# A change to a kernel

A Trainium2 kernel in raw Bass for eight cores. Each change is traced through the code before it is run; then its result is given, and at the end why.

## The reference

~~~python
import math
import jax, jax.numpy as jnp
from jax import lax
import numpy as np
D_MODEL = 1024
BATCH = 32
SEQ = 2048
DEPTH = 4
GRID_W = 64
ROPE_THETA = 10000.0
Q_BLOCK = 128
EPS = 1e-6
MLA_HEADS = 16
MLA_NOPE = 64
MLA_ROPE = 32
MLA_QK = MLA_NOPE + MLA_ROPE
MLA_V = 64
Q_LORA = 384
KV_LORA = 256
GQA_HEADS = 16
GQA_KV_HEADS = 4
GQA_GROUP = GQA_HEADS // GQA_KV_HEADS
GQA_HD = D_MODEL // GQA_HEADS
D_FF = ((8 * D_MODEL + 3 * 256 - 1) // (3 * 256)) * 256
N_MIXERS = 2
N_MLA_LAYERS = (DEPTH + 1) // 2
N_GQA_LAYERS = DEPTH // 2
kernel_name = "interleaved_mla_gqa_axial_swiglu_encoder"
def rmsnorm(x, g):
    xf = x.astype(jnp.float32)
    y = xf * lax.rsqrt(jnp.mean(xf * xf, axis=-1, keepdims=True) + EPS)
    return (y * g.astype(jnp.float32)).astype(x.dtype)
def grid_positions(seq_len):
    rows = seq_len // GRID_W
    row = jnp.repeat(jnp.arange(rows, dtype=jnp.int32), GRID_W)
    col = jnp.tile(jnp.arange(GRID_W, dtype=jnp.int32), rows)
    return row, col
def rope_table(pos, dim):
    inv = ROPE_THETA ** (-jnp.arange(0, dim, 2, dtype=jnp.float32) / dim)
    ang = pos.astype(jnp.float32)[:, None] * inv[None, :]
    return jnp.cos(ang), jnp.sin(ang)
def axial_tables(row, col, rot_dim):
    half = rot_dim // 2
    cr, sr = rope_table(row, half)
    cc, sc = rope_table(col, half)
    return (cr, sr, cc, sc)
def rope_1d(x, cos, sin):
    d2 = x.shape[-1] // 2
    x1, x2 = x[..., :d2], x[..., d2:]
    c = cos[:, None, :]
    s = sin[:, None, :]
    return jnp.concatenate([x1 * c - x2 * s, x2 * c + x1 * s], axis=-1)
def axial_rope(x, tabs):
    cr, sr, cc, sc = tabs
    half = x.shape[-1] // 2
    xf = x.astype(jnp.float32)
    out = jnp.concatenate([rope_1d(xf[..., :half], cr, sr),
                           rope_1d(xf[..., half:], cc, sc)], axis=-1)
    return out.astype(x.dtype)
def blocked_attention(q, k, v, scale):
    B, S, HKV, G, Dk = q.shape
    nb = S // Q_BLOCK
    qb = q.reshape(B, nb, Q_BLOCK, HKV, G, Dk).transpose(1, 0, 2, 3, 4, 5)
    def one_block(q_blk):
        s = jnp.einsum('bqkgd,bskd->bkgqs', q_blk, k,
                       preferred_element_type=jnp.float32) * scale
        p = jax.nn.softmax(s, axis=-1).astype(v.dtype)
        return jnp.einsum('bkgqs,bskd->bqkgd', p, v)
    out = lax.map(one_block, qb)
    Dv = v.shape[-1]
    return out.transpose(1, 0, 2, 3, 4, 5).reshape(B, S, HKV * G, Dv)
def mla_mixer(h, w_in, q_lora_norm, w_uq, kv_lora_norm, w_ukv, q_norm, k_norm, w_o, tabs):
    B, S, _ = h.shape
    lat = h @ w_in
    c_q = rmsnorm(lat[..., :Q_LORA], q_lora_norm)
    c_kv = rmsnorm(lat[..., Q_LORA:Q_LORA + KV_LORA], kv_lora_norm)
    k_r = lat[..., Q_LORA + KV_LORA:][:, :, None, :]
    q = (c_q @ w_uq).reshape(B, S, MLA_HEADS, MLA_QK)
    kv = (c_kv @ w_ukv).reshape(B, S, MLA_HEADS, MLA_NOPE + MLA_V)
    k_nope, v = kv[..., :MLA_NOPE], kv[..., MLA_NOPE:]
    q_nope = rmsnorm(q[..., :MLA_NOPE], q_norm[:MLA_NOPE])
    q_rope = axial_rope(rmsnorm(q[..., MLA_NOPE:], q_norm[MLA_NOPE:]), tabs)
    k_nope = rmsnorm(k_nope, k_norm[:MLA_NOPE])
    k_rope = axial_rope(rmsnorm(k_r, k_norm[MLA_NOPE:]), tabs)
    k_rope = jnp.broadcast_to(k_rope, (B, S, MLA_HEADS, MLA_ROPE))
    q_full = jnp.concatenate([q_nope, q_rope], axis=-1)[:, :, :, None, :]
    k_full = jnp.concatenate([k_nope, k_rope], axis=-1)
    o = blocked_attention(q_full, k_full, v, MLA_QK ** -0.5)
    return o.reshape(B, S, MLA_HEADS * MLA_V) @ w_o
def gqa_mixer(h, w_qkv, q_norm, k_norm, w_o, tabs):
    B, S, _ = h.shape
    qkv = h @ w_qkv
    nq = GQA_HEADS * GQA_HD
    nk = GQA_KV_HEADS * GQA_HD
    q = qkv[..., :nq].reshape(B, S, GQA_HEADS, GQA_HD)
    k = qkv[..., nq:nq + nk].reshape(B, S, GQA_KV_HEADS, GQA_HD)
    v = qkv[..., nq + nk:].reshape(B, S, GQA_KV_HEADS, GQA_HD)
    q = axial_rope(rmsnorm(q, q_norm), tabs)
    k = axial_rope(rmsnorm(k, k_norm), tabs)
    q = q.reshape(B, S, GQA_KV_HEADS, GQA_GROUP, GQA_HD)
    o = blocked_attention(q, k, v, GQA_HD ** -0.5)
    return o.reshape(B, S, GQA_HEADS * GQA_HD) @ w_o
def swiglu(h, w_gate_up, w_down):
    gu = h @ w_gate_up
    g, u = gu[..., :D_FF], gu[..., D_FF:]
    return (jax.nn.silu(g) * u) @ w_down
def setup_inputs(seed: int = 0) -> dict:
    key = jax.random.key(seed)
    ks = jax.random.split(key, 20)
    def w(k, shape, fan_in):
        return jax.random.normal(k, shape, jnp.float32) * (fan_in ** -0.5)
    def gain(k, shape):
        return 1.0 + 0.02 * jax.random.normal(k, shape, jnp.float32)
    LA, LB, L = N_MLA_LAYERS, N_GQA_LAYERS, DEPTH
    return {
        "x": jax.random.normal(ks[0], (BATCH, SEQ, D_MODEL), jnp.float32),
        "mla_norm": gain(ks[1], (LA, D_MODEL)),
        "mla_w_in": w(ks[2], (LA, D_MODEL, Q_LORA + KV_LORA + MLA_ROPE), D_MODEL),
        "mla_q_lora_norm": gain(ks[3], (LA, Q_LORA)),
        "mla_w_uq": w(ks[4], (LA, Q_LORA, MLA_HEADS * MLA_QK), Q_LORA),
        "mla_kv_lora_norm": gain(ks[5], (LA, KV_LORA)),
        "mla_w_ukv": w(ks[6], (LA, KV_LORA, MLA_HEADS * (MLA_NOPE + MLA_V)), KV_LORA),
        "mla_q_norm": gain(ks[7], (LA, MLA_QK)),
        "mla_k_norm": gain(ks[8], (LA, MLA_QK)),
        "mla_w_o": w(ks[9], (LA, MLA_HEADS * MLA_V, D_MODEL), MLA_HEADS * MLA_V),
        "gqa_norm": gain(ks[10], (LB, D_MODEL)),
        "gqa_w_qkv": w(ks[11], (LB, D_MODEL, (GQA_HEADS + 2 * GQA_KV_HEADS) * GQA_HD), D_MODEL),
        "gqa_q_norm": gain(ks[12], (LB, GQA_HD)),
        "gqa_k_norm": gain(ks[13], (LB, GQA_HD)),
        "gqa_w_o": w(ks[14], (LB, GQA_HEADS * GQA_HD, D_MODEL), GQA_HEADS * GQA_HD),
        "ffn_norm": gain(ks[15], (L, D_MODEL)),
        "ffn_w_gate_up": w(ks[16], (L, D_MODEL, 2 * D_FF), D_MODEL),
        "ffn_w_down": w(ks[17], (L, D_FF, D_MODEL), D_FF),
    }
def reference(x, mla_norm, mla_w_in, mla_q_lora_norm, mla_w_uq, mla_kv_lora_norm,
              mla_w_ukv, mla_q_norm, mla_k_norm, mla_w_o, gqa_norm, gqa_w_qkv,
              gqa_q_norm, gqa_k_norm, gqa_w_o, ffn_norm, ffn_w_gate_up, ffn_w_down):
    S = x.shape[1]
    row, col = grid_positions(S)
    mla_tabs = axial_tables(row, col, MLA_ROPE)
    gqa_tabs = axial_tables(row, col, GQA_HD)
    for i in range(DEPTH):
        j = i // N_MIXERS
        if i % N_MIXERS == 0:
            h = rmsnorm(x, mla_norm[j])
            x = x + mla_mixer(h, mla_w_in[j], mla_q_lora_norm[j], mla_w_uq[j],
                              mla_kv_lora_norm[j], mla_w_ukv[j], mla_q_norm[j],
                              mla_k_norm[j], mla_w_o[j], mla_tabs)
        else:
            h = rmsnorm(x, gqa_norm[j])
            x = x + gqa_mixer(h, gqa_w_qkv[j], gqa_q_norm[j], gqa_k_norm[j],
                              gqa_w_o[j], gqa_tabs)
        h = rmsnorm(x, ffn_norm[i])
        x = x + swiglu(h, ffn_w_gate_up[i], ffn_w_down[i])
    return x
~~~

## The kernel

This version passes the check below. Parts that the changes do not touch are left out, as marked.

~~~python
import numpy as np
import ml_dtypes
from contextlib import ExitStack
from itertools import chain
import concourse.bass as bass
import concourse.mybir as mybir
from concourse.bass_utils import run_bass_kernel_spmd
F32 = mybir.dt.float32
BF16 = mybir.dt.bfloat16
ALU = mybir.AluOpType
AF = mybir.ActivationFunctionType
D = 1024
S = 2048
NCORE = 8
DFF = 2816
NJ = DFF // 128
EPS = 1e-6
DEPTH = 4
EH = [0, 1, 2, 3, 8, 9, 10, 11]
OH = [4, 5, 6, 7, 12, 13, 14, 15]
M_IN = 0
M_KR = M_IN + 5 * 1024
M_ROPE = M_KR + 768
M_WO = M_ROPE + 4 * 2176
M_END = M_WO + 8 * 1024
G_K = 0
G_V = G_K + 2 * 1024
G_Q = G_V + 2 * 1024
G_WO = G_Q + 8 * 1024
G_END = G_WO + 8 * 1024
ATT_END = max(M_END, G_END)
FFN_GU = ATT_END
FFN_DN = FFN_GU + NJ * 2048
XL = FFN_DN + 8 * NJ * 128
def pair_off(p):
    return M_ROPE + (p // 2) * 2176 + 384 + (p % 2) * 896
def _pcols():
    off = 0
    cols = {}
# ... lines 40 to 51 left out
PCOL, NPAR = _pcols()
# ... lines 53 to 94 left out
def _host_layout(inp):
    wb = np.zeros((DEPTH, 128, XL), np.float32)
    par = np.zeros((128, NPAR), np.float32)
    def kc_slab(w, cols):
        k = w.shape[0] // 128
        return w[:, cols].reshape(k, 128, len(cols)).transpose(1, 0, 2).reshape(128, -1)
    def put(i, off, a):
        wb[i, :, off:off + a.shape[1]] = a
    ar = np.arange
    for i in range(DEPTH):
        j = i // 2
        if i % 2 == 0:
# ... lines 107 to 128 left out
            par[:, PCOL[("mla_qn", j)]] = np.tile(inp["mla_q_norm"][j][:64], 2)
            par[:, PCOL[("mla_qr", j)]] = np.tile(inp["mla_q_norm"][j][64:96], 4)
            par[:, PCOL[("mla_kn", j)]] = np.tile(inp["mla_k_norm"][j][:64], 2)
            par[64:96, PCOL[("mla_kr", j)]] = inp["mla_k_norm"][j][64:96]
        else:
# ... lines 134 to 144 left out
            par[:, PCOL[("gqa_q", j)]] = np.tile(inp["gqa_q_norm"][j], 2)
            par[:, PCOL[("gqa_k", j)]] = np.tile(inp["gqa_k_norm"][j], 2)
# ... lines 147 to 157 left out
    def __init__(self, name, excl=False):
        self.name = name
        self.w = None
        self.r = {}
        self.excl = excl
ENGS = ("pe", "act", "dve", "pool", "sp")
LIMIT = 16000
class Plan:
    def __init__(self):
        self.ops = {e: [] for e in ENGS}
        self.cnt = {e: 0 for e in ENGS}
        self.gen = {e: 0 for e in ENGS}
        self.waited = {e: {} for e in ENGS}
        self.dcnt = {}
        self.inckeys = []
        self._incset = set()
    def _addkey(self, k):
        if k not in self._incset:
            self._incset.add(k)
            self.inckeys.append(k)
# ... lines 178 to 218 left out
    def _mark(self, tk, reads, writes):
# ... lines 220 to 229 left out
        for b in writes:
            b.w = tk
            b.r = {}
    def op(self, eng, fn, reads=(), writes=(), signal=True):
        if any(b.excl for b in reads):
            writes = list(writes) + [b for b in reads if b.excl]
            reads = [b for b in reads if not b.excl]
        waits = self._need(eng, self._collect(reads, writes))
        if signal:
# ... lines 239 to 244 left out
            self._addkey(key)
            self.ops[eng].append((waits, fn, key, 1))
        else:
            g, c = self.gen[eng], self.cnt[eng]
# ... lines 249 to 251 left out
            tk = (("e", eng, g), c + 1)
            self.ops[eng].append((waits, fn, None, 0))
        self._mark(tk, reads, writes)
        return tk
    def dma(self, q, fn, semid, reads=(), writes=()):
        waits = self._need(q, self._collect(reads, writes))
        key = ("d", semid)
        self.dcnt[key] = self.dcnt.get(key, 0) + 16
        tk = (key, self.dcnt[key])
        self._addkey(key)
        self.ops[q].append((waits, fn, key, 16))
        self._mark(tk, reads, writes)
        return tk
    def last_tickets(self):
        tks = []
        for e in ("pe", "act", "dve", "pool"):
            if self.gen[e] > 0 or self.cnt[e] > 0:
                tks.append((("e", e, self.gen[e]), self.cnt[e]))
        return tks
    def barrier(self, extra=()):
        tks = self.last_tickets() + list(extra)
        for e in ENGS:
            waits = self._need(e, tks)
            if waits:
                self.ops[e].append((waits, None, None, 0))
    def wait_only(self, eng, tks):
        waits = self._need(eng, tks)
        if waits:
            self.ops[eng].append((waits, None, None, 0))
LAYERS = (0, 1, 2, 3)
MAIN_COST = {0: 2999.0, 1: 2768.0}
FILL_COST = 2112.0
class Banks:
    def __init__(self, items):
        self.free = list(items)
    def get(self):
        return self.free.pop(0)
    def put(self, b):
        self.free.append(b)
class WStream:
    def __init__(self, slots, bufs, fetch, pieces):
        self.slots = slots
        self.bufs = bufs
        self.fetch = fetch
        self.pieces = pieces
        self.n = len(slots)
        self.head = 0
        self.started = False
    def start(self):
        self.started = True
        for i in range(min(self.n, len(self.pieces))):
            self.fetch(i % self.n, self.pieces[i])
    def take(self):
        if not self.started:
            self.start()
        i = self.head
        self.head += 1
        return i
    def slot(self, i):
        return self.slots[i % self.n], self.bufs[i % self.n]
    def done(self, i):
        if i + self.n < len(self.pieces):
            self.fetch(i % self.n, self.pieces[i + self.n])
END = object()
def merge(gens):
    st = [[g, 0.0, w, None] for (g, w) in gens if g is not None]
    while st:
        st.sort(key=lambda s: s[1] / s[2])
        for s in st:
            if s[3] is not None:
                if not s[3]():
                    continue
                s[3] = None
            v = next(s[0], END)
            if v is END:
                st.remove(s)
            elif callable(v):
                s[3] = v
            else:
                s[1] += v or 0.0
            break
        else:
            raise RuntimeError("both streams wait")
def adv(g, n):
    for _ in range(n):
        v = next(g, END)
        if callable(v):
            yield v
            next(g, END)
def build_nc(n_seq=4, layers=LAYERS):
    nc = bass.Bass("TRN2", target_bir_lowering=False)
    xin = nc.dram_tensor("xT", [n_seq, D, S], F32, kind="ExternalInput").ap()
    wfp = nc.dram_tensor("wblob", [DEPTH, 128, XL], F32, kind="ExternalInput").ap()
    par_d = nc.dram_tensor("params", [128, NPAR], F32, kind="ExternalInput").ap()
    cm_d = nc.dram_tensor("cmat", [128, 640], BF16, kind="ExternalInput").ap()
    tab_d = nc.dram_tensor("tabs", [2, 4, 128, 1024], BF16, kind="ExternalInput").ap()
    wbf = nc.dram_tensor("wbf", [DEPTH, 128, XL], BF16, kind="Internal").ap()
    xres = nc.dram_tensor("xres", [n_seq, D, S], F32, kind="Internal").ap()
    yout = nc.dram_tensor("yT", [n_seq, D, S], F32, kind="ExternalOutput").ap()
    P = Plan()
    with ExitStack() as es:
        def sb(name, shape, dt):
            return es.enter_context(nc.sbuf_tensor(name, shape, dt))
        def ps(name, shape):
            return es.enter_context(nc.psum_tensor(name, shape, F32))
        NT = 72
        R = sb("R_sb", [128, NT * 512], BF16)
        V = sb("V_sb", [128, 2 * 16 * 192], BF16)
        XN = sb("XN_sb", [128, 8 * 512], F32)
        XRF = sb("XRF_sb", [128, 3 * 512], F32)
        HF = sb("HF_sb", [128, 8 * 512], BF16)
        ACTT = sb("ACT_sb", [128, NJ * 512], BF16)
        FW = sb("FW_sb", [128, 6 * 1408], BF16)
        AW = sb("AW_sb", [128, 4 * 1024], BF16)
        TAB = sb("TAB_sb", [128, 2 * 1024], BF16)
        PTT = sb("PT_sb", [128, 3 * 1024], BF16)
        CM = sb("CM_sb", [128, 640], BF16)
        PAR = sb("PAR_sb", [128, NPAR], F32)
        GS = sb("GS_sb", [128, 3 * 512], F32)
        SG = sb("SG_sb", [128, 3 * 512], F32)
        RSF = sb("RSF_sb", [128, 512], F32)
        RST = sb("RST_sb", [128, 2 * 512], F32)
        RQ = sb("RQ_sb", [128, 4 * 512], BF16)
        SQA = sb("SQA_sb", [128, 512], F32)
        SQN = sb("SQN_sb", [128, 512], BF16)
        SQT = sb("SQ_sb", [128, 2 * 512], BF16)
        QGT = sb("QG_sb", [128, 2 * 512], BF16)
        TA = sb("TA_sb", [128, 512], F32)
        TB = sb("TB_sb", [128, 512], F32)
        RDEN = sb("RDEN_sb", [128, 512], F32)
        psS = [ps("psS0", [128, 1024]), ps("psS1", [128, 1024])]
        psX = [ps(f"psX{i}", [128, 512]) for i in range(4)]
        def cols(t, i, n=512):
            return t[:, i * n:(i + 1) * n]
        tb_ = [Buf(f"t{i}") for i in range(NT)]
        vb = [[Buf(f"v{i}_{t}") for t in range(4)] for i in range(2)]
        xnb = [Buf(f"xn{i}") for i in range(8)]
        xrfb = [Buf(f"xrf{i}") for i in range(3)]
        hfb = [Buf(f"hf{i}") for i in range(8)]
# ... lines 391 to 394 left out
        ptb = [Buf(f"pt{i}") for i in range(3)]
        gsb = [Buf(f"gs{i}") for i in range(3)]
        sgb = [Buf(f"sg{i}") for i in range(3)]
        rsfb, tab_, tbb, rdb = Buf("rsf"), Buf("ta"), Buf("tb"), Buf("rden")
# ... lines 399 to 404 left out
        bS = [[Buf(f"S{i}{h}", True) for h in range(2)] for i in range(2)]
        xd = {(s_, kc, tt): Buf(f"xd{s_}_{kc}_{tt}") for s_ in range(n_seq) for kc in range(8) for tt in range(4)}
        wreg = {}
        SB = Banks([(psS[i][:, h * 512:(h + 1) * 512], bS[i][h]) for i in range(2) for h in range(2)])
        XB = Banks([(psX[i][:, :], Buf(f"X{i}", True)) for i in range(4)])
        def tile(i, r0=0, r1=128):
            return R[r0:r1, i * 512:(i + 1) * 512]
        def vview(p):
            return V[:, p * 3072:(p + 1) * 3072].rearrange("p (a c b) -> p a c b", c=3, b=64)
        ones_ap = CM[:, C_ONES:C_ONES + 128]
        def pcol(name, idx, k=0, R_=128, r0=0):
            c = PCOL[(name, idx)] + k
            return PAR[r0:R_, c:c + 1]
        def mm(out, lhsT, rhs, start, stop, reads, writes, signal):
            P.op("pe", lambda e: e.matmul(out, lhsT=lhsT, rhs=rhs, start=start, stop=stop), reads, writes, signal)
        def act(out, in_, func, reads, writes, scale=1.0, bias=0.0):
            P.op("act", lambda e: e.activation(out=out, in_=in_, func=func, bias=bias, scale=scale), reads, writes)
        def tt_(eng, out, in0, in1, op, reads, writes):
            P.op(eng, lambda e: e.tensor_tensor(out=out, in0=in0, in1=in1, op=op), reads, writes)
        def ts_(eng, out, in0, scalar, op, reads, writes):
            P.op(eng, lambda e: e.tensor_scalar(out=out, in0=in0, scalar1=scalar, scalar2=None, op0=op), reads, writes)
        def stt_(eng, out, in0, scalar, in1, reads, writes):
            P.op(eng, lambda e: e.scalar_tensor_tensor(out=out, in0=in0, scalar=scalar, in1=in1, op0=ALU.mult, op1=ALU.mult), reads, writes)
        def copy_(eng, out, in_, reads, writes):
            P.op(eng, lambda e: e.tensor_copy(out=out, in_=in_), reads, writes)
        def dma(q, out, in_, semid, reads, writes):
            P.dma(q, lambda e: e.dma_start(out=out, in_=in_), semid, reads, writes)
        def memset_(eng, out, v, writes):
            P.op(eng, lambda e: e.memset(out, v), [], writes)
        dma("sp", CM[:], cm_d, "cm", [], [cmb])
        dma("sp", PAR[:], par_d, "par", [], [parb])
        CH = 4096
        casts = []
        for li in layers:
# ... lines 439 to 442 left out
            for (rname, c0, c1) in regs + [("gu", FFN_GU, FFN_DN), ("dn", FFN_DN, XL)]:
# ... lines 444 to 448 left out
                rb.w = (("d", f"cast{li}{rname}"), 16 * len(spans))
        def cast_next(n=1):
            for _ in range(n):
                if casts:
                    li, rname, (c0, c1) = casts.pop(0)
                    if P.cnt["pe"]:
                        P.wait_only("pool", [(("e", "pe", P.gen["pe"]), P.cnt["pe"])])
                    dma("pool", wbf[li, :, c0:c1], wfp[li, :, c0:c1], f"cast{li}{rname}", [], [])
        cast_next(sum(1 for c in casts if c[0] == layers[0] and c[1] in ("in", "pair", "wo")))
        memset_("dve", V[:], 1.0, vb[0] + vb[1])
        stages = [(p * 2 + s_, li) for p in range(n_seq // 2) for li in layers for s_ in range(2)]
        last_li = layers[-1]
        fpieces, apieces = [], []
        for (sq_, li) in stages:
# ... lines 463 to 482 left out
        def fetch_into(sbt, width, bufs, name):
            def fetch(s_, piece):
                li, rn, off, n = piece
                dma("sp", sbt[:, s_ * width: s_ * width + n], wbf[li, :, off:off + n], f"{name}{s_}", [wreg[(li, rn)]], [bufs[s_]])
            return fetch
        fw = WStream([FW[:, i * 1408:(i + 1) * 1408] for i in range(6)], fwb, fetch_into(FW, 1408, fwb, "fw"), fpieces)
        aw = WStream([AW[:, i * 1024:(i + 1) * 1024] for i in range(4)], awb, fetch_into(AW, 1024, awb, "aw"), apieces)
        tok = set()
        lock = [False]
        def norm_gen(gname, gi, src, sq_, tt, need, hap, hbufs, rs, rsb, banks):
            yield lambda: not lock[0] and (need is None or need in tok)
            lock[0] = True
            for kc in range(8):
                dma("sp", cols(XN, kc), src[sq_, kc * 128:(kc + 1) * 128, tt * 512:(tt + 1) * 512], f"xn{kc}", [xd[(sq_, kc, tt)]], [xnb[kc]])
            yield None
            for kc in range(8):
                act(hap(kc), cols(XN, kc), AF.Square, [xnb[kc]], [hbufs[kc]])
                if kc:
                    src0, sb0 = (hap(0), hbufs[0]) if kc == 1 else (SQA[:], sqab)
                    dst0, db0 = (SQN[:], sqnb) if kc == 7 else (SQA[:], sqab)
                    tt_("pool", dst0, src0, hap(kc), ALU.add, [sb0, hbufs[kc]], [db0])
                yield None
            b = banks.get()
            mm(b[0], ones_ap, SQN[:], True, True, [sqnb, cmb], [b[1]], True)
            act(rs, b[0], AF.Ln, [b[1]], [rsb], scale=1.0 / D, bias=EPS)
            act(rs, rs, AF.Exp, [rsb], [rsb], scale=-0.5)
            banks.put(b)
            yield None
            for kc in range(8):
                stt_("dve", hap(kc), cols(XN, kc), pcol(gname, gi, kc), rs, [xnb[kc], rsb, parb], [hbufs[kc]])
                if kc == 7:
                    lock[0] = False
                yield None
        def h_tiles(k, tt):
            if stages[k][1] % 2 == 0:
                return [40 + c for c in range(8)] if tt == 0 else [c * 4 + tt - 1 for c in range(8)]
            if tt == 1:
                return [c * 4 + 2 for c in range(8)]
            base = (48, 0, 64, 56)[tt]
            return [base + c for c in range(8)]
        def main_norm(k, tt):
            sq_, li = stages[k]
            gname = "mla_norm" if li % 2 == 0 else "gqa_norm"
            first = li == layers[0]
            need = None if first else ("f", sq_, layers[layers.index(li) - 1], tt)
            ht = h_tiles(k, tt)
            return norm_gen(gname, li // 2, xin if first else xres, sq_, tt, need,
                            lambda kc: tile(ht[kc]), [tb_[i] for i in ht], RDEN[:], rdb, XB)
        class NormPipe:
            def __init__(self, k):
                self.n = 0
                self.gen = chain.from_iterable(main_norm(k, tt) for tt in range(4))
            def adv(self, n):
                for _ in range(n):
                    v = next(self.gen, END)
                    if callable(v):
                        yield v
                        next(self.gen, END)
                    self.n += 1
            def upto(self, n):
                if n > self.n:
                    yield from self.adv(n - self.n)
        pipes = {}
        def pipe(k):
            if k not in pipes and k < len(stages):
                pipes[k] = NormPipe(k)
            return pipes.get(k)
        def ffn_norm(k, tt):
            sq_, li = stages[k]
            return norm_gen("ffn_norm", li, xres, sq_, tt, ("a", sq_, li, tt),
                            lambda kc: cols(HF, kc), hfb, RSF[:], rsfb, XB)
        def ffn_stage(k):
            sq_, li = stages[k]
            last = li == last_li
            dst = yout if last else xres
            if k == 0:
                g = ffn_norm(0, 0)
                while True:
                    v = next(g, END)
                    if v is END:
                        break
                    yield v if callable(v) else 1.0
            def load_x(m, t):
                r = m % 3
                dma("sp", cols(XRF, r), xres[sq_, m * 128:(m + 1) * 128, t * 512:(t + 1) * 512], f"xrf{r}", [xd[(sq_, m, t)]], [xrfb[r]])
            pend = []
            def tick(n):
                for e_ in pend:
                    e_[0] -= n
                while pend and pend[0][0] <= 0:
                    pend.pop(0)[1]()
            def sig1(s_):
                act(cols(SG, s_), cols(GS, s_), AF.Exp, [gsb[s_]], [sgb[s_]], scale=-1.0)
            def sig2(s_):
                act(cols(SG, s_), cols(SG, s_), AF.Ln, [sgb[s_]], [sgb[s_]], bias=1.0)
                act(cols(SG, s_), cols(SG, s_), AF.Exp, [sgb[s_]], [sgb[s_]], scale=-1.0)
            def gmul(j, s_):
                tt_("pool", cols(ACTT, j), cols(GS, s_), cols(SG, s_), ALU.mult, [gsb[s_], sgb[s_]], [actb[j]])
            for t in range(4):
# ... lines 582 to 637 left out
                tok.add(("f", sq_, li, t))
        def cast_hook(k, u, kp):
            if kp != 4:
                return
            if k < 2:
                if u % (3 - k) == 0:
                    lim = layers[0] if k == 0 else layers[min(1, len(layers) - 1)]
                    if casts and casts[0][0] <= lim:
                        cast_next()
            elif u % 4 == 0 and casts and casts[0][0] <= layers[min(1 + k // 2, len(layers) - 1)]:
                cast_next()
        tabn = [0]
        def load_tab(kind, tt):
            r = tabn[0] % 2
            tabn[0] += 1
            dma("sp", cols(TAB, r, 1024), tab_d[kind, tt], f"tab{r}", [], [tabb[r]])
            return r
        def rope_tail(Rn, l, r, rot_ap, bones_ap, banks, outs):
            b2, b3 = banks.get(), banks.get()
            mm(b2[0][0:Rn, :], bones_ap, cols(SQT, l)[0:Rn, :], True, True, [sqb[l], cmb], [b2[1]], True)
            mm(b3[0][0:Rn, :], rot_ap, cols(QGT, l)[0:Rn, :], True, True, [qgb[l], cmb], [b3[1]], True)
            rs = cols(RST, l)
            act(rs[0:Rn, :], b2[0][0:Rn, :], AF.Ln, [b2[1]], [rstb[l]], bias=EPS)
            act(rs[0:Rn, :], rs[0:Rn, :], AF.Exp, [rstb[l]], [rstb[l]], scale=-0.5)
            tab = cols(TAB, r, 1024)
            tt_("dve", TA[0:Rn, :], cols(QGT, l)[0:Rn, :], tab[0:Rn, 0:512], ALU.mult, [qgb[l], tabb[r]], [tab_])
            tt_("dve", TB[0:Rn, :], b3[0][0:Rn, :], tab[0:Rn, 512:1024], ALU.mult, [b3[1], tabb[r]], [tbb])
            tt_("dve", TA[0:Rn, :], TA[0:Rn, :], TB[0:Rn, :], ALU.add, [tab_, tbb], [tab_])
            for (oap, obufs, r0, r1) in outs:
                tt_("dve", oap, TA[r0:r1, :], rs[r0:r1, :], ALU.mult, [tab_, rstb[l]], obufs)
            banks.put(b2)
            banks.put(b3)
        deferred = []
        def push_norm(bank, o0, oap, obufs, on_dve):
            d0 = 64 - o0
            rd = RDEN[o0:o0 + 64, :]
# ... lines 674 to 681 left out
            def fin():
                tt_("dve", oap, bank[0][o0:o0 + 64, :], rd, ALU.mult, [bank[1], rdb], obufs)
                XB.put(bank)
            deferred.append(fin)
        def attention(units, hook, scale, on_dve=False):
            n = len(units) * 8
            def qk(i):
                u = units[i // 8]
                s_ = i % 2
                for hh in range(2):
                    kt = 2 * (i % 8) + hh
                    k_ap, k_b = u["k"](kt)
                    q_ap, q_b = u["q"]
                    mm(psS[s_][:, hh * 512:(hh + 1) * 512], k_ap, q_ap, True, True, [k_b, q_b], [bS[s_][hh]], hh == 1)
                act(cols(PTT, i % 3, 1024), psS[s_][:, :], AF.Exp, [bS[s_][0], bS[s_][1]], [ptb[i % 3]], scale=scale)
            qk(0)
            yield 2.0
            ob = None
            for i in range(n + 1):
                if i + 1 < n:
                    qk(i + 1)
                    yield 2.0
                if i < n:
                    c = hook(i // 8, i % 8)
                    if c:
                        yield c
                if i:
                    u = units[(i - 1) // 8]
                    kp = (i - 1) % 8
                    if kp == 0:
                        ob = XB.get()
                    for hh in range(2):
                        kt = 2 * kp + hh
                        v_ap, v_b = u["v"](kt)
                        mm(ob[0], v_ap, cols(PTT, (i - 1) % 3, 1024)[:, hh * 512:(hh + 1) * 512], kt == 0, kt == 15, [ptb[(i - 1) % 3], v_b], [ob[1]], hh == 1)
                    for _ in range(2):
                        if deferred:
                            deferred.pop(0)()
                    if kp == 7:
                        push_norm(ob, u["o0"], u["out"][0], u["out"][1], on_dve)
                    yield 2.0
            while deferred:
                deferred.pop(0)()
        def wo_tile(m):
            return 32 + 2 * m if m < 4 else 48 + 2 * m
        def load_wo(li, m):
            base = wo_tile(m)
            off = (M_WO if li % 2 == 0 else G_WO) + m * 1024
            dma("sp", R[:, base * 512:base * 512 + 1024], wbf[li, :, off:off + 1024], f"wo{m}", [wreg[(li, "wo")]], [tb_[base], tb_[base + 1]])
        def wo_phase(k, otile):
            sq_, li = stages[k]
            nxt = pipe(k + 1)
            nsched = {0: 2, 1: 2, 2: 2, 3: 2, 6: 1, 8: 2, 9: 2, 10: 2, 11: 2, 29: 1, 30: 4, 31: 4}
            base2 = 40 if nxt is not None and stages[k + 1][1] % 2 == 1 else 48
            first = li == layers[0]
            src = xin if first else xres
            def xslot(g):
                r = g % 8
                i = 64 + 2 * r if r < 4 else base2 + 2 * (r - 4)
                return r, R[:, i * 512:(i + 2) * 512].bitcast(F32), [tb_[i], tb_[i + 1]]
            def load_x(g):
                tt, m = g // 8, g % 8
                r, xap, xb_ = xslot(g)
                dma("sp", xap, src[sq_, m * 128:(m + 1) * 128, tt * 512:(tt + 1) * 512], f"xrm{r}", [xd[(sq_, m, tt)]], xb_)
            for g in range(4):
                load_x(g)
            if nxt is not None:
                yield from nxt.adv(1)
            for g in range(32):
                tt, m = g // 8, g % 8
                if g + 4 < 32:
                    load_x(g + 4)
                wt = wo_tile(m)
                w = R[:, wt * 512:wt * 512 + 1024]
                b = SB.get()
                for c in range(8):
                    mm(b[0], w[:, c * 128:(c + 1) * 128], tile(otile(c, tt)), c == 0, c == 7, [tb_[wt], tb_[wt + 1], tb_[otile(c, tt)]], [b[1]], c == 7)
                    if c == 3:
                        yield 4.0
                r, xap, xb_ = xslot(g)
                tt_("dve", xap, xap, b[0], ALU.add, xb_ + [b[1]], xb_)
                SB.put(b)
                dma("sp", xres[sq_, m * 128:(m + 1) * 128, tt * 512:(tt + 1) * 512], xap, f"xsm{r}", xb_, [xd[(sq_, m, tt)]])
                if m == 7:
                    tok.add(("a", sq_, li, tt))
                if nxt is not None:
                    yield from nxt.adv(nsched.get(g, 0))
                yield 4.0
        def mla_stage(k):
# ... lines 771 to 774 left out
            def LAT(t, c):
                return 48 + 5 * t + c
# ... lines 777 to 781 left out
                def proj(b, nrow, wn):
                    pi = aw.take()
                    w, wbuf = aw.slot(pi)
                    for kc in range(8):
                        mm(b[0][0:nrow, :], w[:, kc * nrow:(kc + 1) * nrow], tile(ht[kc]), kc == 0, kc == 7, [wbuf, tb_[ht[kc]]], [b[1]], kc == 7)
                    aw.done(pi)
                def stat(c0, c1, l, width):
                    bs = XB.get()
                    for c in range(c0, c1):
                        mm(bs[0], ones_ap, tile(c * 4 + 3), c == c0, c == c1 - 1, [tb_[c * 4 + 3], cmb], [bs[1]], c == c1 - 1)
                    act(cols(RST, l), bs[0], AF.Ln, [bs[1]], [rstb[l]], scale=1.0 / width, bias=EPS)
                    act(cols(RST, l), cols(RST, l), AF.Exp, [rstb[l]], [rstb[l]], scale=-0.5)
                    XB.put(bs)
# ... lines 795 to 825 left out
            def piece(key):
                if key not in pidx:
                    pidx[key] = aw.take()
                return aw.slot(pidx[key])
            def pair(p):
                return piece(("p", p))
            qtab = {}
            def qproj(wk, o, qc, gname):
                w, wbuf = piece(wk)
                b = XB.get()
                for kc in range(3):
                    mm(b[0], w[:, o + kc * 128:o + kc * 128 + 128], tile(LAT(qc, kc)), kc == 0, kc == 2, [wbuf, tb_[LAT(qc, kc)]], [b[1]], kc == 2)
                act(cols(SQT, 0), b[0], AF.Square, [b[1]], [sqb[0]])
                ts_("dve", cols(QGT, 0), b[0], pcol(gname, j), ALU.mult, [b[1], parb], [qgb[0]])
                XB.put(b)
                return 3.0
            def r1(q, qc):
                qtab[0] = load_tab(0, qc)
                return qproj(("r", q), 0, qc, "mla_qr")
            def r2(q, qc):
                rope_tail(128, 0, qtab[0], CM[:, C_R32:C_R32 + 128], CM[:, C_B32:C_B32 + 128], XB,
                          [(cols(RQ, qc), [rqb[qc]], 0, 128)])
                if qc == 3:
                    aw.done(pidx[("r", q)])
                return 2.0
            def qtile(g, eo):
                return 68 + 2 * (g % 2) + eo
            def n1(g):
                return qproj(("p", g // 4), 0, g % 4, "mla_qn")
# ... lines 855 to 868 left out
            def qcopy(g):
                for eo in range(2):
                    hq = (2 * (g // 4) + eo) % 4
                    ti = qtile(g, eo)
                    copy_("dve", tile(ti, 64, 96), cols(RQ, g % 4)[32 * hq:32 * hq + 32, :], [rqb[g % 4]], [tb_[ti]])
            def k1(p, t):
                w, wbuf = pair(p)
                b = XB.get()
                for kc in range(2):
                    o = 384 + kc * 128
                    mm(b[0], w[:, o:o + 128], tile(LAT(t, 3 + kc)), kc == 0, kc == 1, [wbuf, tb_[LAT(t, 3 + kc)]], [b[1]], kc == 1)
                copy_("dve", cols(QGT, 1), b[0], [b[1]], [qgb[1]])
                XB.put(b)
                tt_("pool", cols(SQT, 1), cols(QGT, 1), cols(QGT, 1), ALU.mult, [qgb[1]], [sqb[1]])
                return 2.0
# ... lines 884 to 896 left out
            def vg(p, g):
                w, wbuf = pair(p)
                b = XB.get()
                for i in range(4):
                    for kc in range(2):
                        lt = LAT(g, 3 + kc)
                        mm(b[0][:, i * 128:(i + 1) * 128], tile(lt)[:, i * 128:(i + 1) * 128], w[:, 640 + kc * 128:768 + kc * 128],
                           kc == 0, kc == 1, [wbuf, tb_[lt]], [b[1]], i == 3 and kc == 1)
                copy_("dve", vview(p % 2)[:, 4 * g:4 * g + 4, 0:3:2, :], b[0].rearrange("p (a c b) -> p a c b", c=2, b=64), [b[1]], [vb[p % 2][g]])
                XB.put(b)
                return 4.0
# ... lines 908 to 910 left out
            while lane_a or lane_b or lane_c:
# ... lines 912 to 914 left out
                yield 8.0
            def mk_unit(u):
                g, eo = u // 2, u % 2
                p, qc = g // 4, g % 4
                h = 2 * p + eo
                qt = qtile(g, eo)
                vt = V[:, (p % 2) * 3072:(p % 2 + 1) * 3072]
                o0 = eo * 64
                return dict(
                    k=lambda kt: (tile(32 + 4 * (h % 4) + kt // 4, 0, 96)[:, (kt % 4) * 128:(kt % 4 + 1) * 128], tb_[32 + 4 * (h % 4) + kt // 4]),
                    q=(tile(qt, 0, 96), tb_[qt]),
                    v=lambda kt: (vt[:, kt * 192 + o0: kt * 192 + o0 + 128], vb[p % 2][kt // 4]),
                    o0=o0,
                    out=(tile(p * 4 + qc, o0, o0 + 64), [tb_[p * 4 + qc]]),
                )
            def hook(u, kp):
                c = 0.0
                cast_hook(k, u, kp)
                if kp == 0 and 56 <= u < 60:
                    load_wo(li, u - 56)
                elif kp in (2, 4, 6) and u == 62 or (u == 63 and kp == 0):
                    load_wo(li, 4 + (kp // 2 - 1 if u == 62 else 3))
                g, eo = u // 2, u % 2
                p, v = u // 8, u % 8
                if v == 0 and kp == 0 and p < 7:
                    if p % 2 == 1:
                        piece(("r", (p + 1) // 2))
                    pair(p + 1)
                if g + 1 < 32 and eo == 0:
                    if kp == 1:
                        c += n1(g + 1)
                    elif kp == 5:
                        c += n2(g + 1)
                if eo == 1 and kp in (1, 5):
                    rj = None
                    if p == 0 and v // 2 < 3:
                        rj = (0, v // 2 + 1)
                    elif p % 2 == 1 and p < 7:
                        rj = ((p + 1) // 2, v // 2)
                    if rj is not None:
                        c += (r1 if kp == 1 else r2)(*rj)
                if g + 1 < 32 and eo == 1 and kp == 6:
                    qcopy(g + 1)
                if p + 1 < 8:
                    if v < 4 and kp == 2:
                        c += k1(p + 1, v)
                    elif v < 4 and kp == 6:
                        c += k2(p + 1, v)
                    elif v >= 4 and kp == 3:
                        c += vg(p + 1, v - 4)
                return c
            yield from attention([mk_unit(u) for u in range(64)], hook, 96 ** -0.5, k == 0)
            yield from wo_phase(k, lambda c, tt: c * 4 + tt)
        def gqa_stage(k):
            sq_, li = stages[k]
            j = li // 2
            for s_ in range(4):
                r0 = 64 if s_ % 2 == 0 else 0
                memset_("dve", R[r0:r0 + 64, (32 + 4 * s_) * 512:(36 + 4 * s_) * 512], 0.0, [tb_[32 + 4 * s_ + i] for i in range(4)])
            nxt = pipe(k)
            yield from nxt.upto(27)
            for t in range(4):
                yield from nxt.upto(18 * (t + 1))
                ht = h_tiles(k, t)
                rtab = load_tab(1, t)
                def c1(l, gname):
                    pi = aw.take()
                    w, wbuf = aw.slot(pi)
                    b = SB.get()
                    for kc in range(8):
                        mm(b[0], w[:, kc * 128:(kc + 1) * 128], tile(ht[kc]), kc == 0, kc == 7, [wbuf, tb_[ht[kc]]], [b[1]], kc == 7)
                    aw.done(pi)
                    act(cols(SQT, l), b[0], AF.Square, [b[1]], [sqb[l]])
                    g_ap, qg = pcol(gname, j), cols(QGT, l)
                    P.op("act", lambda e: e.activation(out=qg, in_=b[0], func=AF.Identity, bias=0.0, scale=g_ap), [b[1], parb], [qgb[l]])
                    SB.put(b)
                def c2(l, outs):
                    rope_tail(128, l, rtab, CM[:, C_R128:C_R128 + 128], CM[:, C_B128:C_B128 + 128], SB, outs)
                def kouts(p):
                    return [(tile(32 + 4 * (2 * p + eo) + t, eo * 64, eo * 64 + 64), [tb_[32 + 4 * (2 * p + eo) + t]], eo * 64, eo * 64 + 64) for eo in range(2)]
                outs = [kouts(0), kouts(1)] + [[(tile(c * 4 + t), [tb_[c * 4 + t]], 0, 128)] for c in range(8)]
                for n in range(11):
                    if n < 10:
                        if n == 2:
                            pv = [aw.take(), aw.take()]
                            for i2 in range(2):
                                b = SB.get()
                                for i in range(2):
                                    i4 = i2 * 2 + i
# ... lines 1004 to 1015 left out
                        c1(n % 2, "gqa_k" if n < 2 else "gqa_q")
                        yield 8.0
                    if n >= 1:
                        c2((n - 1) % 2, outs[n - 1])
                        yield from nxt.adv({1: 1, 2: 2, 3: 2, 4: 2, 5: 2, 6: 1, 7: 2, 8: 2, 9: 2, 10: 2}[n])
                        yield 2.0
            def mk_unit(c, eo, qc):
                p = c // 4
                sl = 2 * p + eo
                o0 = eo * 64
                vt = V[:, p * 3072:(p + 1) * 3072]
                ti = c * 4 + qc
                return dict(
                    k=lambda kt: (tile(32 + 4 * sl + kt // 4)[:, (kt % 4) * 128:(kt % 4 + 1) * 128], tb_[32 + 4 * sl + kt // 4]),
                    q=(tile(ti), tb_[ti]),
                    v=lambda kt: (vt[:, kt * 192 + o0: kt * 192 + o0 + 128], vb[p][kt // 4]),
                    o0=o0,
                    out=(tile(ti, o0, o0 + 64), [tb_[ti]]),
                )
            units = [mk_unit(c, eo, qc) for c in range(8) for eo in range(2) for qc in range(4)]
            def hook(u, kp):
                cast_hook(k, u, kp)
                if kp == 0 and 40 <= u < 48:
                    load_wo(li, u - 40)
                return 0.0
            yield from attention(units, hook, 64 ** -0.5)
            yield from wo_phase(k, lambda c, tt: c * 4 + tt)
        P.barrier([(("d", "cm"), 16), (("d", "par"), 16)])
        ns = len(stages)
        for k in range(ns + 1):
            gens = []
            if k < ns:
                li = stages[k][1]
                gens.append(((mla_stage if li % 2 == 0 else gqa_stage)(k), MAIN_COST[li % 2]))
            if k > 0:
                gens.append((ffn_stage(k - 1), FILL_COST))
            merge(gens)
        P.wait_only("sp", [(("d", f"xsf{r}"), P.dcnt[("d", f"xsf{r}")]) for r in range(3)])
        sems = {}
        for k in P.inckeys:
            sems[k] = es.enter_context(nc.semaphore("s_" + "_".join(str(t) for t in k)))
        with nc.Block() as block:
            def replay(e, ops):
                for (waits, fn, inc, amt) in ops:
                    for (k, v) in waits:
                        e.wait_ge(sems[k], v)
                    if fn is not None:
                        ins = fn(e)
                        if inc is not None:
                            ins.then_inc(sems[inc], amt)
            @block.sync
            def _(e):
                replay(e, P.ops["sp"])
            @block.tensor
            def _(e):
                replay(e, P.ops["pe"])
            @block.scalar
            def _(e):
                replay(e, P.ops["act"])
            @block.vector
            def _(e):
                replay(e, P.ops["dve"])
            @block.gpsimd
            def _(e):
                replay(e, P.ops["pool"])
    return nc, P
_CONSTS = None
def kernel(**inputs):
# ... lines 1084 to 1087 left out
    if _CONSTS is None:
        _CONSTS = _host_consts()
# ... lines 1090 to 1098 left out
    outs = [np.asarray(r["yT"]).transpose(0, 2, 1) for r in res.results]
    return np.ascontiguousarray(np.concatenate(outs, axis=0)).astype(np.float32, copy=False)
~~~

## The check

Each version is built for the chip and then run in the instruction-level simulator with its race detector on. The run must end, and the outputs must be finite and agree with the reference within bounds. A version can fail by a data race, a semaphore race, a deadlock, NaN or inf, wrong values, a read of memory that it has not written, or a refusal by the build. The simulator fills memory that was never written with NaN and refuses most reads of bytes that still belong to an earlier tile.

## Change 1, to the kernel above

~~~diff
--- before.py
+++ after.py
@@ -489,8 +489,8 @@
         aw = WStream([AW[:, i * 1024:(i + 1) * 1024] for i in range(4)], awb, fetch_into(AW, 1024, awb, "aw"), apieces)
         tok = set()
         lock = [False]
-        def norm_gen(gname, gi, src, sq_, tt, need, hap, hbufs, rs, rsb, banks):
-            yield lambda: not lock[0] and (need is None or need in tok)
+        def norm_gen(gname, gi, src, sq_, tt, need, hap, hbufs, rs, rsb, banks, done=None):
+            yield lambda: not lock[0] and all(t_ in tok for t_ in need)
             lock[0] = True
             for kc in range(8):
                 dma("sp", cols(XN, kc), src[sq_, kc * 128:(kc + 1) * 128, tt * 512:(tt + 1) * 512], f"xn{kc}", [xd[(sq_, kc, tt)]], [xnb[kc]])
@@ -512,6 +512,7 @@
                 stt_("dve", hap(kc), cols(XN, kc), pcol(gname, gi, kc), rs, [xnb[kc], rsb, parb], [hbufs[kc]])
                 if kc == 7:
                     lock[0] = False
+                    tok.add(done)
                 yield None
         def h_tiles(k, tt):
             if stages[k][1] % 2 == 0:
@@ -524,7 +525,9 @@
             sq_, li = stages[k]
             gname = "mla_norm" if li % 2 == 0 else "gqa_norm"
             first = li == layers[0]
-            need = None if first else ("f", sq_, layers[layers.index(li) - 1], tt)
+            need = [] if first else [("f", sq_, layers[layers.index(li) - 1], tt)]
+            if tt == 1 and k > 1:
+                need.append(("fn", k - 1))
             ht = h_tiles(k, tt)
             return norm_gen(gname, li // 2, xin if first else xres, sq_, tt, need,
                             lambda kc: tile(ht[kc]), [tb_[i] for i in ht], RDEN[:], rdb, XB)
@@ -549,8 +552,8 @@
             return pipes.get(k)
         def ffn_norm(k, tt):
             sq_, li = stages[k]
-            return norm_gen("ffn_norm", li, xres, sq_, tt, ("a", sq_, li, tt),
-                            lambda kc: cols(HF, kc), hfb, RSF[:], rsfb, XB)
+            return norm_gen("ffn_norm", li, xres, sq_, tt, [("a", sq_, li, tt)],
+                            lambda kc: cols(HF, kc), hfb, RSF[:], rsfb, XB, ("fn", k) if tt == 0 else None)
         def ffn_stage(k):
             sq_, li = stages[k]
             last = li == last_li
@@ -722,17 +725,82 @@
                     yield 2.0
             while deferred:
                 deferred.pop(0)()
-        def wo_tile(m):
-            return 32 + 2 * m if m < 4 else 48 + 2 * m
-        def load_wo(li, m):
-            base = wo_tile(m)
+        def gqa_attention(k):
+            li = stages[k][1]
+            OU = R[:, 64 * 512:66 * 512].bitcast(F32)
+            oub = [tb_[64], tb_[65]]
+            P4 = [(cols(PTT, i, 1024), [ptb[i]]) for i in range(3)] + [(R[:, 66 * 512:68 * 512], [tb_[66], tb_[67]])]
+            n = 32 * 8
+            later = []
+            def qk(i):
+                c, qc = i // 32, (i // 8) % 4
+                p, ti = c // 4, c * 4 + qc
+                for hh in range(2):
+                    kt = 2 * (i % 8) + hh
+                    kti = 32 + 4 * p + kt // 4
+                    for eo in range(2):
+                        r0 = eo * 64
+                        mm(psS[hh][:, eo * 512:(eo + 1) * 512], tile(kti, r0, r0 + 64)[:, (kt % 4) * 128:(kt % 4 + 1) * 128],
+                           tile(ti, r0, r0 + 64), True, True, [tb_[kti], tb_[ti]], [bS[hh][eo]], eo == 1)
+                for hh in range(2):
+                    pt, pb = P4[2 * (i % 2) + hh]
+                    act(pt, psS[hh][:, :], AF.Exp, bS[hh], pb, scale=64 ** -0.5)
+            def finish(ob, ti):
+                for eo in range(2):
+                    o0, d0 = eo * 64, 64 - eo * 64
+                    copy_("dve", OU[o0:o0 + 64, :], ob[eo][0][o0:o0 + 64, :], [ob[eo][1]], oub)
+                    act(RDEN[o0:o0 + 64, :], ob[eo][0][d0:d0 + 64, :], AF.Ln, [ob[eo][1]], [rdb])
+                    XB.put(ob[eo])
+                later.append(lambda: act(RDEN[:], RDEN[:], AF.Exp, [rdb], [rdb], scale=-1.0))
+                later.append(lambda: tt_("dve", tile(ti), OU, RDEN[:], ALU.mult, oub + [rdb], [tb_[ti]]))
+            qk(0)
+            yield 3.0
+            ob = None
+            for i in range(n + 1):
+                if i + 1 < n:
+                    qk(i + 1)
+                    yield 3.0
+                u, kp = i // 8, i % 8
+                if i < n:
+                    cast_hook(k, 2 * u, kp)
+                    if kp == 0 and 16 <= u < 24:
+                        load_wo(k, u - 16)
+                if later:
+                    later.pop(0)()
+                if i:
+                    j_ = i - 1
+                    c, qc, kq = j_ // 32, (j_ // 8) % 4, j_ % 8
+                    p = c // 4
+                    vt = V[:, p * 3072:(p + 1) * 3072]
+                    if kq == 0:
+                        ob = [XB.get(), XB.get()]
+                    for eo in range(2):
+                        for hh in range(2):
+                            kt = 2 * kq + hh
+                            pt, pb = P4[2 * (j_ % 2) + hh]
+                            mm(ob[eo][0], vt[:, kt * 192 + eo * 64:kt * 192 + eo * 64 + 128], pt[:, eo * 512:(eo + 1) * 512], kt == 0, kt == 15,
+                               pb + [vb[p][kt // 4]], [ob[eo][1]], hh == 1)
+                        yield 2.0
+                    if kq == 7:
+                        finish(ob, c * 4 + qc)
+            while later:
+                later.pop(0)()
+        def wo_tile(k, m):
+            if stages[k][1] % 2 == 0:
+                lo = 32
+            else:
+                lo = 40 if k + 1 < len(stages) and stages[k + 1][1] % 2 == 1 else 48
+            return lo + 2 * m if m < 4 else 48 + 2 * m
+        def load_wo(k, m):
+            li = stages[k][1]
+            base = wo_tile(k, m)
             off = (M_WO if li % 2 == 0 else G_WO) + m * 1024
             dma("sp", R[:, base * 512:base * 512 + 1024], wbf[li, :, off:off + 1024], f"wo{m}", [wreg[(li, "wo")]], [tb_[base], tb_[base + 1]])
         def wo_phase(k, otile):
             sq_, li = stages[k]
             nxt = pipe(k + 1)
             nsched = {0: 2, 1: 2, 2: 2, 3: 2, 6: 1, 8: 2, 9: 2, 10: 2, 11: 2, 29: 1, 30: 4, 31: 4}
-            base2 = 40 if nxt is not None and stages[k + 1][1] % 2 == 1 else 48
+            base2 = 32 if li % 2 == 1 else 40 if nxt is not None and stages[k + 1][1] % 2 == 1 else 48
             first = li == layers[0]
             src = xin if first else xres
             def xslot(g):
@@ -751,7 +819,7 @@
                 tt, m = g // 8, g % 8
                 if g + 4 < 32:
                     load_x(g + 4)
-                wt = wo_tile(m)
+                wt = wo_tile(k, m)
                 w = R[:, wt * 512:wt * 512 + 1024]
                 b = SB.get()
                 for c in range(8):
@@ -931,9 +999,9 @@
                 c = 0.0
                 cast_hook(k, u, kp)
                 if kp == 0 and 56 <= u < 60:
-                    load_wo(li, u - 56)
+                    load_wo(k, u - 56)
                 elif kp in (2, 4, 6) and u == 62 or (u == 63 and kp == 0):
-                    load_wo(li, 4 + (kp // 2 - 1 if u == 62 else 3))
+                    load_wo(k, 4 + (kp // 2 - 1 if u == 62 else 3))
                 g, eo = u // 2, u % 2
                 p, v = u // 8, u % 8
                 if v == 0 and kp == 0 and p < 7:
@@ -968,9 +1036,6 @@
         def gqa_stage(k):
             sq_, li = stages[k]
             j = li // 2
-            for s_ in range(4):
-                r0 = 64 if s_ % 2 == 0 else 0
-                memset_("dve", R[r0:r0 + 64, (32 + 4 * s_) * 512:(36 + 4 * s_) * 512], 0.0, [tb_[32 + 4 * s_ + i] for i in range(4)])
             nxt = pipe(k)
             yield from nxt.upto(27)
             for t in range(4):
@@ -990,9 +1055,8 @@
                     SB.put(b)
                 def c2(l, outs):
                     rope_tail(128, l, rtab, CM[:, C_R128:C_R128 + 128], CM[:, C_B128:C_B128 + 128], SB, outs)
-                def kouts(p):
-                    return [(tile(32 + 4 * (2 * p + eo) + t, eo * 64, eo * 64 + 64), [tb_[32 + 4 * (2 * p + eo) + t]], eo * 64, eo * 64 + 64) for eo in range(2)]
-                outs = [kouts(0), kouts(1)] + [[(tile(c * 4 + t), [tb_[c * 4 + t]], 0, 128)] for c in range(8)]
+                outs = [[(tile(32 + 4 * p + t), [tb_[32 + 4 * p + t]], 0, 128)] for p in range(2)]
+                outs += [[(tile(c * 4 + t), [tb_[c * 4 + t]], 0, 128)] for c in range(8)]
                 for n in range(11):
                     if n < 10:
                         if n == 2:
@@ -1019,26 +1083,7 @@
                         c2((n - 1) % 2, outs[n - 1])
                         yield from nxt.adv({1: 1, 2: 2, 3: 2, 4: 2, 5: 2, 6: 1, 7: 2, 8: 2, 9: 2, 10: 2}[n])
                         yield 2.0
-            def mk_unit(c, eo, qc):
-                p = c // 4
-                sl = 2 * p + eo
-                o0 = eo * 64
-                vt = V[:, p * 3072:(p + 1) * 3072]
-                ti = c * 4 + qc
-                return dict(
-                    k=lambda kt: (tile(32 + 4 * sl + kt // 4)[:, (kt % 4) * 128:(kt % 4 + 1) * 128], tb_[32 + 4 * sl + kt // 4]),
-                    q=(tile(ti), tb_[ti]),
-                    v=lambda kt: (vt[:, kt * 192 + o0: kt * 192 + o0 + 128], vb[p][kt // 4]),
-                    o0=o0,
-                    out=(tile(ti, o0, o0 + 64), [tb_[ti]]),
-                )
-            units = [mk_unit(c, eo, qc) for c in range(8) for eo in range(2) for qc in range(4)]
-            def hook(u, kp):
-                cast_hook(k, u, kp)
-                if kp == 0 and 40 <= u < 48:
-                    load_wo(li, u - 40)
-                return 0.0
-            yield from attention(units, hook, 64 ** -0.5)
+            yield from gqa_attention(k)
             yield from wo_phase(k, lambda c, tt: c * 4 + tt)
         P.barrier([(("d", "cm"), 16), (("d", "par"), 16)])
         ns = len(stages)
@@ -1050,6 +1095,9 @@
             if k > 0:
                 gens.append((ffn_stage(k - 1), FILL_COST))
             merge(gens)
+            if k + 1 < ns:
+                while casts and casts[0][0] <= stages[k + 1][1]:
+                    cast_next()
         P.wait_only("sp", [(("d", f"xsf{r}"), P.dcnt[("d", f"xsf{r}")]) for r in range(3)])
         sems = {}
         for k in P.inckeys:
~~~

### Trace

1. Hunks in order:
   - `norm_gen`: `need` becomes a list, and `tok.add(done)` comes after the last multiply.
   - `main_norm`: for `tt == 1 and k > 1`, adds `("fn", k - 1)`.
   - `ffn_norm`: list form, and the done token for tt 0.
   - New `gqa_attention`: psS banks by hh and eo, four P buffers (PT slots 0-2 plus R tiles 66-67), OU in tiles 64-65, RDEN, two XB banks.
   - `wo_tile`/`load_wo` take k; for GQA `lo` is 40 or 48. `base2` is 32 for GQA stages.
   - `hook` of MLA: call form only.
   - `gqa_stage`: memsets of tiles 32-47 removed, K written as whole 128-row tiles 32+4p+t, old units removed.
   - Main loop: casts flushed after each merge.

2. Token gate: can main and ffn both wait? `NormPipe.adv` folds the callable into the following step, so a norm takes 18 steps. In `wo_phase` the sum is 1 + 2·4 + 1 + 2·4 = 18 through g=11. The tt=1 norm of stage k+1 therefore starts at g=29, and it needs `("fn", k)`. For k=1 that token comes from `ffn_norm(1, 0)`. Only `k == 0` runs its own tt=0 norm at the start of `ffn_stage`, so the others are run from the previous ffn stage, in left-out lines. That norm needs `("a", .., 0)`, added at g=7, which is before g=29. While main waits it holds neither the lock nor an SB bank (`SB.put(b)` precedes). Stage 1's pipe is exempt through `k > 1`. `tok.add(None)` matches no need. On the printed lines the gate opens.

3. K layout without the zero halves. Before, slot 2p+eo held head data in rows eo·64..+64 with zeros elsewhere, and the product used all 128 rows. Now tile 32+4p+t holds both heads, and `tile(kti, r0, r0 + 64)` with `tile(ti, r0, r0 + 64)` contracts 64 rows. The sums are the same. Both operands start at partition 0 or 64, which suits the row tile. The Trainium skill's PSUM page warns of two row tiles writing one bank. Here eo selects the bank (`psS[hh][:, eo*512...]`), so rows 0-63 and rows 64-127 go to different banks. That closes it.

4. Signals. In `qk` the eo=0 matmul is unsignalled and eo=1 signals straight after, so ticket c+1 is real. In PV, hh=0 then hh=1 does the same, with no yield between. The bS buffers are exclusive, so the ACT read becomes a write and the next matmul on that bank is ordered after it.

5. P buffers, run by hand. `qk(i)` writes `P4[2 * (i % 2) + hh]`: i=0 writes slots 0, 1; i=1 writes slots 2, 3; i=2 writes slots 0, 1. The loop body first emits `qk(i + 1)`, then PV for `j_ = i - 1`, reading `P4[2 * (j_ % 2) + hh]`.
   - Before the loop: qk(0) fills slots 0, 1.
   - Trip i=0: qk(1) fills 2, 3; no PV.
   - Trip i=1: qk(2) fills 0, 1; then PV with j_=0 reads 0, 1.

   Is step 0's data still in slots 0, 1 when PV(0) is emitted? i+1 and i-1 have equal parity, and `qk(i + 1)` includes its Exp activations, so the slots already belong to step 2 in program order.

6. Could the dependency plan make PV(0) read the old contents? Exp of step 2 is marked as writer of `ptb[0]` and `ptb[1]`. PV(0) is planned afterwards with `pb` among its reads, so it waits for that Exp. It reads step 2's probabilities on every schedule, without a race. The replaced `attention` had the same lead, but it indexed `i % 3`, where i+1, i and i-1 are three different slots. Here the four buffers hold only two steps.

7. Consequence. Trip i=1 multiplies V of kt 0, 1 by probabilities of kt 4, 5. Trip i=2 multiplies V of kt 2, 3 by those of kt 6, 7. A middle trip, i=100: qk(101) fills slots 2, 3, and PV(99) reads them. For the last two steps of a unit, kq=6 and 7, the probabilities are those of the next unit's query block (kq 0, 1), while V and the accumulator are the old unit's. Trip i=255 has no qk(256), so PV(254) reads its own slots 0, 1, and PV(255) at i=256 reads its own. Thus 254 of 256 steps are mispaired. The denominators sum the same wrong probabilities, so they stay positive and the results finite. Each output is an average of V with weights shifted by 512 keys, partly from other queries.

8. Does softmax hide it? The scores are a normalised q·k times 64**-0.5, with spread near one, so the weights vary by factors of several. Pairing them with other keys gives an attention output largely unrelated in its deviation from the mean. Both GQA layers of every sequence carry it into the residual. The residual dilutes the error to perhaps a few per cent; the bounds are not printed.

9. Remaining places.
   - `finish` copies ob to OU, takes Ln of the denominators into RDEN and returns the banks. At most two XB banks are held, and `XB.get()` at kq=0 follows the earlier puts. ffn's holdings are partly unseen.
   - RDEN is also the main norm's rs, but pipe(k) is finished by `upto(72)` and pipe(k+1) starts after `later` is drained.
   - `later` has two entries, popped on the next two trips, well before the next finish. The tile ti is overwritten after its last q read.
   - Tiles 66-67 are written by Exp before PV reads them.

10. Tiles in `wo_phase`. With GQA next, weights take 40-47 and 56-63, x slots 64-71 and 32-39, and the next norm 48-55. With MLA next, weights take 48-55 and 56-63 and the norm 40-47. None overlap, and K tiles 32-39 are dead by then. The cast flush runs `cast_next` in list order, and each fetch waits for the fixed region count. These close.

11. Weighing: the gate, banks, tiles and casts hold on the printed lines. The slot parity of `P4` against a lead of two steps is certain on every schedule. It is ordered, so no race should be reported, and it is finite. The forecast is wrong values. The remaining doubt is only whether the bounds are loose enough to let a diluted error through.

Verdict before the run: it gives wrong values (chance of passing: 6 in 100).

### Result

The version gave wrong values.

~~~text
output 0 (32, 2048, 1024): relative error 6.339e-02 (under 2e-2 is asked for); farthest at (12, 320, 179): -1.5174460411071777 for -0.9424516558647156
~~~

## Trying a fix

Steps 5 to 7 found this: `P4` keeps two steps while `qk(i + 1)` precedes PV of i - 1. Output 0's relative error 6.339e-02, against 2e-2, is step 8's diluted error. Keeping that lead needs three steps; tiles 68 to 71 are idle during `gqa_attention` and supply the third.

~~~diff
--- before.py
+++ after.py
@@ -730,5 +730,5 @@
             OU = R[:, 64 * 512:66 * 512].bitcast(F32)
             oub = [tb_[64], tb_[65]]
-            P4 = [(cols(PTT, i, 1024), [ptb[i]]) for i in range(3)] + [(R[:, 66 * 512:68 * 512], [tb_[66], tb_[67]])]
+            P6 = [(cols(PTT, i, 1024), [ptb[i]]) for i in range(3)] + [(R[:, i * 512:(i + 2) * 512], [tb_[i], tb_[i + 1]]) for i in (66, 68, 70)]
             n = 32 * 8
             later = []
@@ -744,5 +744,5 @@
                            tile(ti, r0, r0 + 64), True, True, [tb_[kti], tb_[ti]], [bS[hh][eo]], eo == 1)
                 for hh in range(2):
-                    pt, pb = P4[2 * (i % 2) + hh]
+                    pt, pb = P6[2 * (i % 3) + hh]
                     act(pt, psS[hh][:, :], AF.Exp, bS[hh], pb, scale=64 ** -0.5)
             def finish(ob, ti):
@@ -778,5 +778,5 @@
                         for hh in range(2):
                             kt = 2 * kq + hh
-                            pt, pb = P4[2 * (j_ % 2) + hh]
+                            pt, pb = P6[2 * (j_ % 3) + hh]
                             mm(ob[eo][0], vt[:, kt * 192 + eo * 64:kt * 192 + eo * 64 + 128], pt[:, eo * 512:(eo + 1) * 512], kt == 0, kt == 15,
                                pb + [vb[p][kt // 4]], [ob[eo][1]], hh == 1)
~~~

Steps i + 1, i and i - 1 now fall in three different slot pairs, so each PV reads its own step. Tiles 68 to 71 last held h for t = 2 and next hold x slots in `wo_phase`; their buffers order both uses. No SBUF, yield or bank count changes. The remaining risk is a second fault hidden by the wrong values, for instance in the new K layout or `finish`, though both agree on the printed lines. Chance of passing: 91 in 100.

The patched version passed the check.

The run confirms that three slot pairs for a lead of two steps bring the output within bounds; the patched version was not run on a chip. The patch cures the fault and keeps the lead and the four products per step. It gives up tiles 68 to 71 as free space during `gqa_attention`. That the left-out lines of `ffn_stage`, which is merged with it, leave those tiles alone is not printed and rests on the passing run. No other printed loop shows the slip.

## Why change 1 failed

A buffer ring must hold as many steps as are live when the consumer is emitted: the lead plus one. The plan orders accesses in program order and cannot bring back an overwritten step. A chip would be harmed too, because the program itself asks for the wrong products (not run).

The trace in hindsight. The forecast before the first run was right. Steps 5 and 6 decided it: equal parity of i+1 and i-1, then the plan making the product wait for the newer Exp. Recounted, step 7 holds: 254 of 256 steps mispaired, a shift of two steps of 256 keys, or 512. Step 8's "perhaps a few per cent" was an estimate that the result bore out, and the limit in the message settles its doubt about loose bounds. Step 2 relied on left-out `ffn_stage` lines for who runs `ffn_norm(1, 0)`, and step 9 for ffn's bank use; the patched version keeps the gate, the bank pool and the weight tiles and passes, so those doubts settle for the simulator.

To carry over. When a software-pipelined loop is rewritten with new buffer slots, write out for a few trips which step's data each slot holds when the consumer is emitted: a producer issued two steps ahead before the consumer needs three steps' worth of slots, and dependency tracking only orders the overwritten data.
